# A change to a kernel

A Trainium2 kernel in raw Bass. Each change is traced through the code before it is run; then its result is given, and at the end why.

## The inputs

From the reference program:

~~~python
D_MODEL = 1024
BATCH = 1
SEQ = 256
DEPTH = 2
N_EVEN = (DEPTH + 1) // 2
N_ODD = DEPTH // 2
A_WIDTH = D_MODEL // 2
A_HEADS = 4
A_HEAD_DIM = A_WIDTH // A_HEADS
MLSTM_CHUNK = 128
CONV_WIDTH = 5
B_WIDTH = D_MODEL - A_WIDTH
B_GROUPS = 4
B_GROUP_DIM = B_WIDTH // B_GROUPS
SGU_CHUNK = 128
AB_IN = 4 * A_WIDTH + 4 * A_HEADS + 2 * B_WIDTH
C_HEADS = 16
C_NOPE = 64
C_ROPE = 32
C_V = 64
Q_LORA = 384
KV_LORA = 256
C_IN = Q_LORA + KV_LORA + C_ROPE
ROPE_BASE = 10000.0
Q_BLOCK = 128
D_FF = 4 * D_MODEL
EPS = 1e-6
DEPTH_2 = 1
N_HEADS = 16
HEAD_DIM = D_MODEL // N_HEADS
N_MIXERS = 2
CHUNK = 64
LEFT_CHUNKS = 8
BAND = (LEFT_CHUNKS + 1) * CHUNK
REL_CLIP = 128
N_REL = (CHUNK - 1) + REL_CLIP + 1
D_FF_2 = int(math.ceil(D_MODEL * 8 / 3 / 256) * 256)
N_A_LAYERS = (DEPTH_2 + N_MIXERS - 1) // N_MIXERS
RMS_EPS = 1e-6
_drawn_inputs = setup_inputs
def setup_inputs(seed=0):
    out = dict(first_inputs(seed))
    for name, value in second_inputs(seed + 1).items():
        if name != "x":
            out[name + "_2"] = value
    return out
def setup_inputs(seed=0):
    import zlib
    import numpy as np
    out = dict(_drawn_inputs(seed))
    spreads = {}
    factors = {'ab_norm': 2.903,
     'ab_head_g': 7.141,
     'ab_v_g': 7.022,
     'ab_bs': 7.614,
     'c_norm': 8.0,
     'c_q_g': 8.0,
     'c_kv_g': 8.0,
     'g_pre_mix_2': 3.263,
     'g_post_mix_2': 3.514,
     'g_pre_ffn_2': 3.67,
     'g_post_ffn_2': 4.847}
    for name, (base, spread) in spreads.items():
        noise = np.random.default_rng([zlib.crc32(name.encode()), seed]).standard_normal(out[name].shape)
        drawn = base * np.exp(spread * noise) if base else spread * noise
        out[name] = __import__('jax').numpy.asarray(drawn.astype(out[name].dtype))
    for name, factor in factors.items():
        out[name] = (out[name] * factor).astype(out[name].dtype)
    return out
~~~

## The kernel

This version passes the check below. Parts that the changes do not touch are left out, as marked.

~~~python
import math
from contextlib import ExitStack
import concourse.bass as bass
import numpy as np
from concourse import mybir
F32 = mybir.dt.float32
F32R = mybir.dt.float32r
I32 = mybir.dt.int32
ALU = mybir.AluOpType
ACT = mybir.ActivationFunctionType
AX = mybir.AxisListType
P = 128
D = 1024
KB = D // P
S = 256
TB = S // P
# ... lines 17 to 23 left out
C_H, C_NOPE, C_ROPE, C_V = 16, 64, 32, 64
C_QK = C_NOPE + C_ROPE
HALF = C_ROPE // 2
Q_LORA, KV_LORA = 384, 256
C_IN = Q_LORA + KV_LORA + C_ROPE
# ... lines 29 to 39 left out
P_QK, P_VA, P_VB, P_U, P_OA, P_AOUT = 0, 4, 6, 8, 10, 12
# ... lines 41 to 43 left out
P_UKV = P_UQ + 3
P_COUT = P_UKV + 2
P_FFN1 = P_COUT + 4
P_V2 = P_FFN1 + 2 * FC
P_QK2 = P_V2 + 4
P_O2 = P_QK2 + 8
P_GLU = P_O2 + 4
PIECES = P_GLU + 3 * GC
QK_ORDER = (0, 2, 1, 3)
# ... lines 53 to 61 stand in the diff
VEC = {"ab_norm": 0, "ab_head_g": 8, "ab_bs": 12, "c_norm": 16, "c_q_g": 24, "c_kv_g": 27,
       "ffn_norm": 29, "g_pre_mix_2": 45, "g_pre_ffn_2": 53, "final_norm": 61, "ab_conv": 69}
# ... lines 64 to 76 stand in the diff
X_AT = {"ffn0": 0, "c": 4, "ffn1": 8, "fin": 12, "pre": 16, "glu": 20, "out": 24}
XN_AT = {T_AMIX: 0, T_LAT: 2}
ACC_AT = (0, 3, 6, 9, 12, 14)
PAIRS = {t: (2, 3, 0, 1) if t == T_AMIX else tuple(range(T_BANKS[t])) for t in range(len(T_BANKS))}
# ... lines 81 to 86 left out
def build(nc, d, out):
    ctx = ExitStack()
    with ctx:
        def sb(name, shape, dt=F32):
            return ctx.enter_context(nc.sbuf_tensor(name, shape, dt))
        def sem(name):
            return ctx.enter_context(nc.semaphore(name))
        psum = ctx.enter_context(nc.psum_tensor("psum", [P, 8, 512], F32))
# ... lines 95 to 97 left out
        x = sb("x", [P, TB, D])
        xn = sb("xn", [P, TB, D])
        h_both = sb("h_both", [P, KB, 2, S], F32R)
        h_hi, h_lo = h_both[:, :, 0, :], h_both[:, :, 1, :]
        junk = sb("junk", [P, D])
# ... lines 103 to 106 left out
        ident = sb("ident", [P, P])
# ... lines 108 to 116 left out
        n_stat = sum(v[1] for v in JOBS.values())
# ... lines 118 to 180 left out
        taps = xn
# ... lines 182 to 188 left out
        q_tok = cc(TB, C_H * C_QK)
        kfT = cc(C_H, S)
        qfT = cc(C_H, S)
        v_tok = cc(TB, D)
        prob = cc(3, 2 * S)
        krr = cc(TB, C_QK)
        krs = cc(TB, C_ROPE)
        krT = cc(S)
        nmax = cc(2, C_H)
# ... lines 198 to 204 stand in the diff
        v2 = c2(TB, D)
        s2 = c2(2, 3 * P)
        prob2 = c2(4, 3 * P)
        def probT_of(h):
# ... lines 209 to 213 left out
        fin_row = c2(D)
        pm_row = c2(D)
        pf_row = c2(D)
        first_half = sem("first_half")
        arrived = [sem(f"arrived{i}") for i in range(RING)]
        hi_ready = sem("hi_ready")
        lo_ready = sem("lo_ready")
        hi_half = sem("hi_half")
        lo_half = sem("lo_half")
# ... lines 223 to 248 left out
        ss_act = sem("ss_act")
# ... lines 250 to 254 left out
        h_hi_ready = sem("h_hi_ready")
# ... lines 256 to 291 left out
        trig_ready = sem("trig_ready")
# ... lines 293 to 299 left out
        krT_ready = sem("krT_ready")
# ... lines 301 to 303 left out
        evac_k2 = sem("evac_k2")
        evac_vc = sem("evac_vc")
        evac_vc1 = sem("evac_vc1")
        evac_q = sem("evac_q")
# ... lines 308 to 312 left out
        latent_read = sem("latent_read")
        k_made = sem("k_made")
        at_s, at_max, at_exp, at_norm, at_pt, at_ptsb, at_pv = [
# ... lines 316 to 330 left out
        for first, c0 in ((P_VA, 1024), (P_OA, 1536), (P_U, w_uv0), (P_VB, w_uv0 + B_W)):
# ... lines 332 to 366 left out
        def t_base(t):
            return sum(T_BANKS[:t])
# ... lines 369 to 374 left out
        def bank(b, n=1):
            return psum[:, b:b + n, :].rearrange("p b c -> p (b c)")
# ... lines 377 to 416 left out
        def _(sp):
            def load(n, slot, src, wide=PIECE, a=None):
                if not (isinstance(n, int) and n < RING):
                    sp.wait_ge(lo_ready, n - RING + 1)
# ... lines 421 to 452 left out
            sp.dma_start(halves[:, 0:KB // 2, :], SRC[P_QK][:, 0:KB // 2, :]).then_inc(first_half, 16)
            sp.dma_start(halves[:, KB // 2:, :], SRC[P_QK][:, KB // 2:, :]).then_inc(arrived[0], 16)
# ... lines 455 to 488 left out
        def _(pool):
# ... lines 490 to 496 left out
            pool.affine_select(out=ident[:, :], in_=ident[:, :], compare_op=ALU.not_equal, fill=1.0, base=0,
# ... lines 498 to 503 left out
            def rms(name):
                c0, n, w = JOBS[name]
                if name in SS_ACT:
                    pool.wait_ge(ss_act, SS_ACT.index(name) + 1)
# ... lines 508 to 513 left out
            rms("ab0")
            rms("ab1")
# ... lines 516 to 550 left out
            c0 = JOBS["vb"][0]
# ... lines 552 to 556 left out
            pool.tensor_tensor(vb[:, :, :], vb[:, :, :], vg_row.unsqueeze(1).to_broadcast([P, TB, B_W]),
                               ALU.mult).then_inc(vbn_ready, 1)
            rms("ha")
            rms("ffn00")
# ... lines 561 to 567 stand in the diff
                pool.wait_ge(rstd_ready, JOB_AT[f"cq{tb}"] + 1)
                pool.tensor_scalar(q_scale[:, tb:tb + 1], rstd[:, cq:cq + 1], float(C_QK) ** -0.5, rstd[:, c:c + 1],
                                   ALU.mult, ALU.mult).then_inc(q_scaled, 1)
            pool.wait_ge(krT_ready, 1)
            pool.dma_start(kfT[C_NOPE:C_QK, 0:C_H, :],
                           krT[C_NOPE:C_QK, :].unsqueeze(1).to_broadcast([C_ROPE, C_H, S])).then_inc(kfT_rope, 16)
            for name in ("ffn10", "ffn11", "fin0", "fin1", "pre0", "pre1"):
                if name == "ffn10":
                    pool.wait_ge(at_pv[0], C_H)
# ... lines 577 to 585 left out
            def rms_halves(name, i):
                c0, _, w = JOBS[name]
                pool.wait_ge(ss_act, SS_ACT.index(f"{name}h") + 1)
                step(pool.tensor_scalar(msq_h[:, i:i + 1], ssq_h[:, i:i + 1], 1.0 / w, EPS, ALU.mult, ALU.add))
                pool.wait_ge(ss_act, SS_ACT.index(name) + 1)
# ... lines 591 to 601 left out
        def _(act):
# ... lines 603 to 607 left out
            def hi(n):
# ... lines 609 to 613 left out
                for dst, src in zip(views(n, w_hi, False), views(n, raw, True)):
                    ins = act.activation(dst, src, ACT.Copy)
                ins.then_inc(hi_ready, 1)
            def hi_quarter(n, c):
# ... lines 618 to 621 left out
                ins = act.activation(w_hi[:, n % RING, cs], raw[:, n % RING, cs], ACT.Copy)
                if c == 3:
                    ins.then_inc(hi_ready, 1)
            def hi_loop(n0, i):
# ... lines 626 to 628 left out
                act.activation(w_hi[:, slot, :], raw[:, slot, :], ACT.Copy).then_inc(hi_ready, 1)
            def turn(t, *part_of):
                part_of = part_of or (None,)
                for at, q in list(enumerate(PAIRS[t]))[slice(*part_of)]:
# ... lines 633 to 639 left out
                    ins.then_inc(h_hi_ready, 1)
            def mix_hi(t, q, pv, b):
                act.wait_ge(pv, 4 * q + 4)
                act.activation(mix_part(t, q, h_hi, g_hi), blocks(b), ACT.Copy).then_inc(h_hi_ready, 1)
            sums = [0]
            def squares(src, c, scale=1.0, to=ssq):
                if sums[0]:
                    act.wait_ge(ss_act, sums[0])
                sums[0] += 1
                act.activation(junk[:, 0:src.shape[-1]], src, ACT.Square, scale=scale,
                               accum_out=to[:, c:c + 1]).then_inc(ss_act, 1)
# ... lines 651 to 654 left out
            def row_out(n, b):
                act.wait_ge(row_spread, n + 1)
                act.activation(r_row[:, :], bank(b)[:, 0:S], ACT.Copy).then_inc(row_ready, 1)
            def rs(name, i=0):
                c = JOBS[name][0] + i
                return rstd[:, c:c + 1]
# ... lines 661 to 663 left out
            act.activation(cols[:, 0:KB], bank(0)[:, 0:KB], ACT.Copy).then_inc(cols_ready, 1)
            act.wait_ge(cols_ready, 1)
            for c in range(2):
# ... lines 667 to 669 left out
                act.activation(w_hi[:, 0, cs], raw[:, 0, cs], ACT.Copy).then_inc((hi_half, hi_ready)[c], 1)
# ... lines 671 to 683 left out
            act.activation(cols[:, KB:], bank(3)[:, KB:VECS], ACT.Copy).then_inc(cols_ready, 1)
# ... lines 685 to 706 left out
            act.wait_ge(rstd_ready, JOB_AT["ab1"] + 1)
# ... lines 708 to 719 left out
            act.activation(a_col[:, :, :], tc[:, 0], ACT.Copy).then_inc(gcols_ready, 1)
            act.activation(e_col[:, :, :], tc[:, 1], ACT.Exp, scale=-1.0).then_inc(gcols_ready, 1)
            act.wait_ge(gcols_ready, 2)
            def decay_of(u):
# ... lines 724 to 727 left out
                for s0, (c0, c1) in enumerate([((0, 256), (256, 384)), ((0, 128), (128, 384))][back]):
                    ins = act.activation(w[:, c0:c1], w[:, c0:c1], ACT.Exp, bias=a_col[:, s0, at:at + 1], scale=-1.0)
# ... lines 730 to 734 left out
            for tb in range(TB):
                act.activation(vb[:, tb, :], bank(tb), ACT.Gelu_apprx_tanh, scale=rs(f"ab{tb}"))\
# ... lines 737 to 744 left out
            for tb in range(TB):
                act.activation(u_act[:, tb, :], bank(6 + tb), ACT.Gelu_apprx_tanh, scale=rs(f"ab{tb}"))\
# ... lines 747 to 751 left out
            for tb in range(TB):
                act.activation(oa[:, tb, :], bank(tb), ACT.Sigmoid, scale=rs(f"ab{tb}")).then_inc(evac_oa, 1)
# ... lines 754 to 761 left out
            def ffn(first, hb, t, jobs, x_at, between=None):
# ... lines 763 to 765 left out
                def hidden(c, r):
                    act.wait_ge(mul_out, hb + c + 1)
                    act.activation(g_hi[:, r, :], g_mul[:, r, :], ACT.Copy).then_inc(g_hi_ready, 1)
# ... lines 769 to 786 left out
            ffn(P_FFN0, 0, T_FFN0, ("ffn00", "ffn01"), X_AT["ffn0"], sines)
            turn(T_C)
            hi(P_CIN + RING - 1)
            squares_x(("c0", "c1"), X_AT["c"], (3, 4))
            act.wait_ge(rstd_ready, JOB_AT["c1"] + 1)
# ... lines 792 to 799 stand in the diff
                    for k in ks:
                        b, at = LATENT_AT[k]
                        ins = act.activation(h_hi[:, k, tb * P:(tb + 1) * P],
                                             bank(b)[:, at + tb * P:at + (tb + 1) * P], ACT.Copy,
                                             scale=gain(T_LAT, k))
                    ins.then_inc(h_hi_ready, 1)
            def turn_latent_kv():
                act.wait_ge(turned, turned_base(T_LAT + 1))
                for k in LATENT_KV:
                    b, at = LATENT_AT[k]
                    ins = act.activation(h_hi[:, k, :], bank(b)[:, at:at + S], ACT.Copy, scale=gain(T_LAT, k))
                ins.then_inc(h_hi_ready, 1)
# ... lines 812 to 817 left out
            def q_out(j):
                act.wait_ge(piece_used, P_UQ + j + 1)
                act.wait_ge(q_scaled, 2)
                for tb in range(TB):
                    ins = act.activation(q_tok[:, tb, j * 512:(j + 1) * 512], bank(UQ_BANKS[j] + tb), ACT.Copy,
                                         scale=q_scale[:, tb:tb + 1])
                ins.then_inc(evac_q, 1)
# ... lines 825 to 831 stand in the diff
                hi(P_UQ + j + RING)
            def k_out(j):
                act.wait_ge(k_made, j + 1)
                act.activation(kfT[0:C_NOPE, 8 * j:8 * j + 8:2, :],
                               bank((6, 2)[j], 2)[0:C_NOPE, :].rearrange("p (h t) -> p h t", h=4), ACT.Copy)\
                    .then_inc(evac_k, 1)
            def qf_out(n):
                act.wait_ge(qf_turned, n + 1)
                act.activation(qfT[0:C_QK, 2 * n:2 * n + 2, :],
                               bank(QF_BANKS[n])[0:C_QK, :].rearrange("p (h t) -> p h t", h=2), ACT.Copy)\
                    .then_inc(qf_ready, 1)
            k_out(0)
            act.activation(junk[:, 512:513], mone[:, 0:1], ACT.Exp)
            hi_quarter(P_COUT + 1, 0)
            hi_quarter(P_COUT + 1, 1)
            k_out(1)
# ... lines 848 to 854 stand in the diff
            ins.then_inc(evac_vc1, 1)
            def exp_c(h):
                act.wait_ge(at_max[0], h + 1)
# ... lines 858 to 863 left out
            def copy_pc(h):
                act.wait_ge(at_pt[0], h + 1)
                if h >= 4:
# ... lines 867 to 882 stand in the diff
            ffn(P_FFN1, FC, T_FFN1, ("ffn10", "ffn11"), X_AT["ffn1"])
            turn(T_2)
            hi(P_V2 + RING - 1)
            squares_x(("fin0", "fin1"), X_AT["fin"], (3, 4))
            hi(P_V2 + RING)
            squares_x(("pre0", "pre1"), X_AT["pre"])
            for n in range(2):
# ... lines 890 to 893 left out
                for tb in range(TB):
                    act.activation(v2[:, tb, n * 512:(n + 1) * 512], bank(2 * n + tb), ACT.Copy,
# ... lines 896 to 899 left out
            def copy_pt(h):
                act.wait_ge(at_pt[1], h + 1)
                if h >= 4:
                    act.wait_ge(at_pv[1], h - 3)
                act.activation(probT_of(h)[:, 0:3 * P], bank(4 + h % 2)[:, 0:3 * P], ACT.Copy).then_inc(at_ptsb[1], 1)
            def exp2(h):
# ... lines 906 to 908 left out
                for qb, (c0, c1) in enumerate(((0, P), (P, 3 * P))):
                    ins = act.activation(prob2[:, h % 4, c0:c1], s2[:, h % 2, c0:c1], ACT.Exp, scale=-1.0,
                                         bias=nmax2[:, qb, h:h + 1], accum_out=psm2[:, qb, h:h + 1])
                ins.then_inc(at_exp[1], 1)
            for j in range(8):
# ... lines 914 to 919 left out
                if j in (5, 7):
                    mix_hi(T_2MIX, (j - 5) // 2, at_pv[1], OUT2[(j - 5) // 2])
                if j < 7:
                    hi(P_QK2 + j + RING)
            for p in range(6, H2 // 2 + 1):
# ... lines 925 to 931 left out
                if p == 7:
                    mix_hi(T_2MIX, 2, at_pv[1], OUT2[2])
# ... lines 934 to 936 left out
            mix_hi(T_2MIX, 3, at_pv[1], OUT2[3])
            hi(P_O2 + RING)
            def squares_0(stage, job, pre):
                act.wait_ge(acc_part, ACC_AT[stage] + 1)
                squares(bank(0, 2), JOBS[job][0], pre)
            def squares_1(stage, last, job, pre, i, half):
                if half == 0:
                    act.wait_ge(acc_part, ACC_AT[stage] + 2)
                    squares(bank(2), i, pre, ssq_h)
# ... lines 946 to 948 left out
            def turn_glu(tb):
                for q in range(KB // 2):
# ... lines 951 to 955 left out
                    ins.then_inc(h_hi_ready, 1)
# ... lines 957 to 970 left out
            def glu_hi(c, r):
                act.wait_ge(mul_out, hb + c + 1)
                act.activation(g_hi[:, r, :], g_mul[:, r, :], ACT.Copy).then_inc(g_hi_ready, 1)
# ... lines 974 to 998 left out
        def _(dve):
# ... lines 1000 to 1004 left out
            def lo(n):
                if n >= PIECES:
                    return
                dve.wait_ge(hi_ready, n + 1)
                for dst, src, high in zip(views(n, w_lo, False), views(n, raw, True), views(n, w_hi, False)):
                    ins = dve.tensor_tensor(dst, src, high, ALU.subtract)
                ins.then_inc(lo_ready, 1)
            def lo_quarter(n, c):
                if c == 0:
                    dve.wait_ge(hi_ready, n + 1)
                cs = slice(c * width(n) // 4, (c + 1) * width(n) // 4)
                ins = dve.tensor_tensor(w_lo[:, n % RING, cs], raw[:, n % RING, cs], w_hi[:, n % RING, cs],
                                        ALU.subtract)
                if c == 3:
                    ins.then_inc(lo_ready, 1)
            def lo_loop(n0, i):
                slot = n0 % RING
                dve.wait_ge(hi_ready, n0 + 1 + 6 * i)
                dve.tensor_tensor(w_lo[:, slot, :], raw[:, slot, :], w_hi[:, slot, :], ALU.subtract)\
                    .then_inc(lo_ready, 1)
            def turn(t, *part_of):
                part_of = part_of or (None,)
                for at, q in list(enumerate(PAIRS[t]))[slice(*part_of)]:
                    dve.wait_ge(h_hi_ready, t_base(t) + at + 1)
# ... lines 1029 to 1034 left out
            def rs(name, i=0):
                c = JOBS[name][0] + i
                return rstd[:, c:c + 1]
# ... lines 1038 to 1073 left out
            for c in range(2):
                turn(T_AB, 2 * c, 2 * c + 2)
                cs = slice(c * PIECE // 2, (c + 1) * PIECE // 2)
                dve.wait_ge((hi_half, hi_ready)[c], 1)
                dve.tensor_tensor(w_lo[:, 0, cs], raw[:, 0, cs], w_hi[:, 0, cs], ALU.subtract)\
                    .then_inc((lo_half, lo_ready)[c], 1)
# ... lines 1080 to 1086 left out
            rs_wait("ab1")
# ... lines 1088 to 1116 left out
            def qk_out(j):
                dve.wait_ge(piece_used, P_QK + j + 1)
# ... lines 1119 to 1217 left out
            c1 = JOBS["ha"][0]
            dve.tensor_reduce(ssq[:, c1:c1 + 8], sq_g, AX.X, ALU.add).then_inc(ss_dve, 1)
# ... lines 1220 to 1223 left out
            for tb in range(TB):
                dve.tensor_tensor(xn[:, tb, 0:A_W], hsum[:, tb, :], oa[:, tb, :], ALU.mult).then_inc(xn_ready, 1)
# ... lines 1226 to 1284 left out
            ffn(P_FFN0, 0, T_C, ("ffn00", "ffn01"), 1, tables)
            dve.memset(krr[:, :, 0:C_NOPE], 0.0).then_inc(krr_zero, 1)
            lo(P_CIN - 1 + RING)
            def rope(first, second, out_lo, out_hi, cos, sin, t):
                dve.tensor_tensor(t[0], first, cos, ALU.mult)
                dve.tensor_tensor(t[1], second, sin, ALU.mult)
                dve.tensor_tensor(t[2], first, sin, ALU.mult)
# ... lines 1292 to 1298 stand in the diff
                    for k in ks:
                        b, at = LATENT_AT[k]
                        ins = dve.scalar_tensor_tensor(
                            out=h_lo[:, k, tb * P:(tb + 1) * P], in0=bank(b)[:, at + tb * P:at + (tb + 1) * P],
                            scalar=gain(T_LAT, k), in1=h_hi[:, k, tb * P:(tb + 1) * P], op0=ALU.mult,
                            op1=ALU.subtract)
                    ins.then_inc(h_lo_ready, 1)
            def turn_latent_kv():
                dve.wait_ge(h_hi_ready, t_base(T_LAT + 1))
                for k in LATENT_KV:
                    b, at = LATENT_AT[k]
                    ins = dve.scalar_tensor_tensor(
                        out=h_lo[:, k, :], in0=bank(b)[:, at:at + S],
                        scalar=gain(T_LAT, k), in1=h_hi[:, k, :], op0=ALU.mult, op1=ALU.subtract)
                ins.then_inc(h_lo_ready, 1)
            dve.wait_ge(cin_half, 1)
            dve.tensor_copy(xn[:, 0, 0:Q_LORA], bank(0)[:, 0:Q_LORA]).then_inc(xn_ready, 1)
            lo(P_CIN + RING)
# ... lines 1317 to 1325 stand in the diff
            turn_latent_q(1)
            lo(P_CIN + 1 + RING)
            latent_kv(1)
            dve.wait_ge(latent_read, 2)
            dve.wait_ge(trig_ready, 1)
            rope(krs[:, :, 0:HALF], krs[:, :, HALF:], krr[:, :, C_NOPE:C_NOPE + HALF], krr[:, :, C_NOPE + HALF:],
                 trig[:, 0], trig[:, 1], rk).then_inc(krr_ready, 1)
# ... lines 1333 to 1336 left out
            qv = q_tok[:, :, :].rearrange("p t (h e) -> p t h e", h=C_H)
            cs = [trig[:, i].unsqueeze(2).to_broadcast([P, TB, C_H, HALF]) for i in range(2)]
            dve.wait_ge(evac_q, 3)
            for tb in range(TB):
                rope(qv[:, tb, :, C_NOPE:C_NOPE + HALF], qv[:, tb, :, C_NOPE + HALF:],
                     qv[:, tb, :, C_NOPE:C_NOPE + HALF], qv[:, tb, :, C_NOPE + HALF:],
                     cs[0][:, tb], cs[1][:, tb], [t[:, tb] for t in rp]).then_inc(q_roped, 1)
            def k_out(j):
                dve.wait_ge(evac_k, j + 1)
                dve.tensor_copy(kfT[0:C_NOPE, 8 * j + 1:8 * j + 8:2, :],
                                bank((6, 2)[j], 2)[C_NOPE:P, :].rearrange("p (h t) -> p h t", h=4)).then_inc(evac_k2, 1)
            def qf_out(n):
                dve.wait_ge(qf_turned, n + 1)
                dve.tensor_copy(qfT[0:C_QK, 2 * n:2 * n + 2, :],
                                bank(QF_BANKS[n])[0:C_QK, :].rearrange("p (h t) -> p h t", h=2))\
                    .then_inc(qf_even, 1)
            dve.wait_ge(piece_used, P_UKV + 1)
            for half in range(TB):
                ins = dve.tensor_copy(v_tok[:, half, 0:512], bank(half))
            ins.then_inc(evac_vc, 1)
            k_out(0)
# ... lines 1358 to 1364 stand in the diff
                dve.tensor_tensor(mix_part(t, q, h_lo, g_lo), blocks(b), mix_part(t, q, h_hi, g_hi), ALU.subtract)\
                    .then_inc(h_lo_ready, 1)
            def head_max(h):
# ... lines 1368 to 1373 left out
                for qb, part in enumerate(parts):
                    ins = dve.tensor_scalar(part, part, inv[:, qb, h:h + 1], None, ALU.mult)
                ins.then_inc(at_norm[layer], 1)
# ... lines 1377 to 1393 stand in the diff
            seam(2, P_COUT + 3, T_FFN1)
            ffn(P_FFN1, FC, T_2, ("ffn10", "ffn11"), 3)
            lo(P_V2 + RING - 1)
            dve.wait_ge(rows2_loaded, 48)
            for tb in range(TB):
                rs_wait(f"fin{tb}")
                for half in range(2):
                    cs = slice(half * 512, (half + 1) * 512)
                    dve.scalar_tensor_tensor(out=x[:, tb, cs], in0=x[:, tb, cs], scalar=rs(f"fin{tb}"),
                                             in1=fin_row[:, cs], op0=ALU.mult, op1=ALU.mult).then_inc(x_ready, 1)
            rs_wait("pre1")
            c0, c1 = JOBS["fin0"][0], JOBS["pre0"][0]
            dve.tensor_tensor(r_both[:, :], rstd[:, c0:c0 + TB], rstd[:, c1:c1 + TB], ALU.mult)\
# ... lines 1407 to 1413 left out
            def bias_max(h):
# ... lines 1415 to 1417 left out
                for qb, (c0, c1, last) in enumerate(((0, P, P - 1), (P, 3 * P, S - 1))):
                    ins = dve.tensor_tensor_reduce(s2[:, h % 2, c0:c1], bank(2 + h % 2)[:, c0:c1],
# ... lines 1420 to 1424 left out
            for j in range(8):
# ... lines 1426 to 1437 left out
                if j in (5, 7):
                    mix_lo(T_2MIX, (j - 5) // 2, OUT2[(j - 5) // 2])
# ... lines 1440 to 1447 left out
            mix_lo(T_2MIX, 2, OUT2[2])
            mix_lo(T_2MIX, 3, OUT2[3])
            lo(P_O2 + RING)
            def add_normed(tb, job):
                rs_wait(job)
                for half in range(2):
                    cs = slice(half * 512, (half + 1) * 512)
                    dve.scalar_tensor_tensor(out=x[:, tb, cs], in0=xn[:, tb, cs], scalar=rs(job),
                                             in1=x[:, tb, cs], op0=ALU.mult, op1=ALU.add).then_inc(x_ready, 1)
            def post_norm_0(job, pre, row):
                dve.wait_ge(ss_act, SS_ACT.index(job) + 1)
# ... lines 1459 to 1461 left out
            def weigh_1(job, pre, row, half):
                dve.wait_ge(ss_act, SS_ACT.index(job + ("h", "")[half]) + 1)
# ... lines 1464 to 1466 left out
            def turn_glu(tb):
                for q in range(KB // 2):
                    dve.wait_ge(h_hi_ready, t_base(T_GLU) + tb * KB // 2 + q + 1)
# ... lines 1470 to 1529 left out
        def _(pe):
            def product(dst, stat, mov, first, last, shared=False):
                pe.matmul(dst, stat[0], mov[0], start=first, stop=False, skip_group_check=shared)
                pe.matmul(dst, stat[0], mov[1], start=False, stop=False, skip_group_check=shared)
                return pe.matmul(dst, stat[1], mov[0], start=False, stop=last, skip_group_check=shared)
            def h_block(k, tb=None, t=None):
                if tb is None:
                    return h_hi[:, k, :], h_lo[:, k, :]
                if t == T_2MIX:
                    return [mix_part(t, k // 2, a, b)[:, k % 2, tb * P:(tb + 1) * P]
                            for a, b in ((h_hi, g_hi), (h_lo, g_lo))]
                return h_hi[:, k, tb * P:(tb + 1) * P], h_lo[:, k, tb * P:(tb + 1) * P]
            def split(n):
                pe.wait_ge(lo_ready, n + 1)
# ... lines 1544 to 1570 left out
            def h_wait(t, k):
                pe.wait_ge(h_lo_ready, t_base(t) + PAIRS[t].index(k // 2) + 1)
            def stationary_slice(slot, t, b, i, between=None, first_use=False):
                wh = w_hi[:, slot, :].rearrange("p (k c) -> p k c", k=KB)
                wl = w_lo[:, slot, :].rearrange("p (k c) -> p k c", k=KB)
                f = i // 2
                for k in range((i % 2) * KB // 2, (i % 2 + 1) * KB // 2):
                    if first_use and f == 0 and k % 2 == 0:
                        h_wait(t, k)
# ... lines 1580 to 1589 left out
            def stationary_both(slot, b):
                wh = w_hi[:, slot, :].rearrange("p (k c) -> p k c", k=KB)
                wl = w_lo[:, slot, :].rearrange("p (k c) -> p k c", k=KB)
# ... lines 1593 to 1600 left out
            def stationary_seam(slot, t, b, x_at):
                wh = w_hi[:, slot, :].rearrange("p (k c) -> p k c", k=KB)
                wl = w_lo[:, slot, :].rearrange("p (k c) -> p k c", k=KB)
                for q in range(KB // 2):
                    h_wait(t, 2 * q)
# ... lines 1606 to 1613 left out
            def moving_slice(first, j, banks, i, t=None, half=None):
                if i == 0:
                    split(first + j)
                wh, wl = part(w_hi, first + j, 4), part(w_lo, first + j, 4)
                tb = i // 2
                if t is not None and tb == 0:
                    h_wait(t, 4 * j + 2 * (i % 2))
# ... lines 1621 to 1629 left out
            def out_cols(act_of, n_slot, tb, h, first, last):
                wh = w_hi[:, n_slot, :].rearrange("p (k c) -> p k c", k=2)
                wl = w_lo[:, n_slot, :].rearrange("p (k c) -> p k c", k=2)
                for k in range(2):
                    ins = product(bank(2 * tb + h), act_of(k, tb),
                                  (wh[:, k, h * 512:(h + 1) * 512], wl[:, k, h * 512:(h + 1) * 512]),
# ... lines 1636 to 1662 left out
            def mixed(t, j):
                k0 = 2 * PAIRS[t][j]
                return lambda k, tb: h_block(k0 + k, tb, t)
            def mixed_wait(first, t, j):
                split(first + j)
                h_wait(t, 2 * PAIRS[t][j])
# ... lines 1669 to 1684 left out
            pe.transpose(bank(0)[:, 0:KB], vecs[0:KB, :], ident[0:KB, 0:KB]).then_inc(vecs_turned, 1)
            warm(3)
            turn(T_AB)
            warm(8)
            pe.wait_ge(cols_ready, 1)
# ... lines 1690 to 1706 stand in the diff
            for k in range(KB):
                ins = product(bank(7)[0:3 * QUAD + A_H, 0:S],
                              (gw_hi[:, k, 0:3 * QUAD + A_H], gw_lo[:, k, 0:3 * QUAD + A_H]), h_block(k),
                              k == 0, k == KB - 1)
            ins.then_inc(gates_done, 1)
            pe.wait_ge(ws_loaded, 16)
            for g in range(B_G):
                pe.transpose(bank(1)[:, g * P:(g + 1) * P], ws_raw[:, g, :], ident[:, :])
            pe.wait_ge(vecs_loaded, 16 * (len(VEC) - 1))
            pe.transpose(bank(3)[:, 0:VECS], vecs[:, :], ident[0:VECS, 0:VECS]).then_inc(vecs_turned, 1)
            split(P_QK + 1)
            stationary((P_QK + 1) % RING, T_AB, QK_ORDER[1])
            split(P_QK + 2)
            pe.wait_ge(cols_ready, 2)
            stationary((P_QK + 2) % RING, T_AB, QK_ORDER[2])
            split(P_QK + 3)
            stationary((P_QK + 3) % RING, T_AB, QK_ORDER[3])
            pe.wait_ge(rows_ready, 1)
            pe.wait_ge(row_ready, 1)
            for q, rows in enumerate((a_row, mt_row)):
                for tb in range(TB):
                    at = (2 * q + tb) * ROWS
                    ins = pe.transpose(bank(6)[:, at:at + ROWS], rows[0:ROWS, tb * P:(tb + 1) * P],
                                       ident[0:ROWS, 0:ROWS])
# ... lines 1731 to 1804 left out
            def ffn(first, hb, t, x_at, x_next):
                split(first)
                stationary_seam(first % RING, t, 4, x_at)
                def chunk(c, j, i):
                    n = first + 1 + 2 * j
                    split(n + 12 * i)
# ... lines 1811 to 1813 left out
                    split(n + 1 + 12 * i)
# ... lines 1815 to 1825 left out
                split(n)
# ... lines 1827 to 1829 left out
            def turn_latent(tb, k0, k1):
                pe.wait_ge(xn_ready, XN_AT[T_LAT] + (2 if k0 else 0) + tb + 1)
                for k in range(k0, k1):
                    b, at = LATENT_AT[k]
                    ins = pe.transpose(bank(b)[:, at + tb * P:at + (tb + 1) * P], xn[:, tb, k * P:(k + 1) * P],
                                       ident[:, :])
                    if k in (0, 2) or tb == TB - 1 and k == k1 - 1:
                        ins.then_inc(turned, 1)
            def latent_wait(n):
                pe.wait_ge(h_lo_ready, t_base(T_LAT) + n + 1)
            def latent_in(j, tb):
                n, (k0, k1) = P_CIN + j, ((0, 3), (3, 6), (6, 8))[j]
                wh, wl = part(w_hi, n, k1 - k0), part(w_lo, n, k1 - k0)
                for k in range(k0, k1):
                    if j == 1 and tb == 1 and k == k0 + 1:
# ... lines 1845 to 1852 stand in the diff
            latent_in(0, 0)
            turn_late(X_AT["c"])
            latent_in(0, 1).then_inc(piece_used, 1)
            split(P_CIN + 1)
            latent_in(1, 0)
            split(P_CIN + 2)
# ... lines 1859 to 1861 left out
            for j in range(3):
                n = P_UQ + j
                split(n)
                wh, wl = part(w_hi, n, 3), part(w_lo, n, 3)
                if j:
# ... lines 1867 to 1880 stand in the diff
                        if j == 0 and k < 2:
                            latent_wait(2 * tb + k)
                        ins = product(bank(UQ_BANKS[j] + tb), h_block(k, tb), (wh[:, k, :], wl[:, k, :]),
                                      k == 0, k == 2)
                ins.then_inc(piece_used, 1)
            def qf_wait(n):
                if n % 2:
                    pe.wait_ge(qf_ready, n // 2 + 1)
                else:
                    pe.wait_ge(qf_even, n // 2 + 1)
            def qf_turn(n):
                for i in range(2):
                    h = 2 * n + i
                    for tb in range(TB):
                        at = i * S + tb * P
                        ins = pe.transpose(bank(QF_BANKS[n])[0:C_QK, at:at + P],
                                           q_tok[:, tb, h * C_QK:(h + 1) * C_QK], ident[:, :])
                ins.then_inc(qf_turned, 1)
            latent_wait(2 * TB)
            pe.wait_ge(krT_ready, 1)
            for j in range(2):
                n = P_UKV + j
                split(n)
                wh, wl = part(w_hi, n, 2), part(w_lo, n, 2)
                pe.wait_ge(evac_q, 2 + j)
                for pair in range(4):
                    hs = slice(pair * P, (pair + 1) * P)
                    for k in range(2):
                        ins = product(bank((6, 2)[j], 2)[:, pair * S:(pair + 1) * S],
                                      (wh[:, k, hs], wl[:, k, hs]), h_block(3 + k), k == 0, k == 1)
                ins.then_inc(k_made, 1)
                if j == 1:
                    pe.wait_ge(q_roped, 2)
                    pe.wait_ge(evac_vc, 1)
# ... lines 1915 to 1932 stand in the diff
                    pe.wait_ge(at_exp[0], h - 1)
                for qb in range(2):
                    ins = pe.matmul(bank(6 + h % 2)[:, qb * S:(qb + 1) * S], qfT[0:C_QK, h, qb * P:(qb + 1) * P],
                                    kfT[0:C_QK, h, :], start=True, stop=True)
                ins.then_inc(at_s[0], 1)
            def c_turn(h):
                pe.wait_ge(at_norm[0], h + 1)
                if h == 0:
                    pe.wait_ge(evac_k2, 2)
                if h >= 2:
                    pe.wait_ge(at_ptsb[0], h - 1)
                for kb in range(2):
                    for qb in range(2):
                        at = kb * S + qb * P
                        ins = pe.transpose(bank(2 + h % 2)[:, at:at + P],
                                           prob[:, h % 3, qb * S + kb * P:qb * S + (kb + 1) * P], ident[:, :])
                ins.then_inc(at_pt[0], 1)
            def c_pv(h):
# ... lines 1951 to 1955 left out
                if h % 4 == 1 and h >= 8:
                    h_wait(T_CMIX, 2 * (h // 4 - 2))
                c0 = (h // 2 % 2) * S
                for kb in range(2):
                    for g in (h - 1, h):
                        rows = slice(C_V * (g % 2), C_V * (g % 2 + 1))
                        ins = pe.matmul(psum[rows, 4 + g // 4 % 2, c0:c0 + S], v_tok[:, kb, g * C_V:(g + 1) * C_V],
# ... lines 1963 to 1973 stand in the diff
                cs = slice(h * 512, (h + 1) * 512)
                for k in ks:
                    ins = product(bank(2 * tb + h), h_block(2 * j + k, tb), (wh[:, k, cs], wl[:, k, cs]),
                                  j == 0 and k == 0, False)
                return ins
            def c_fill(i):
                if i < 9:
                    return
                j, q = (i - 9) // 4, (i - 9) % 4
# ... lines 1983 to 1990 stand in the diff
                    c_out(j, 0, q)
            for i in range(C_H + 3):
                if i < C_H:
                    c_scores(i)
                c_fill(i)
                if 0 <= i - 2 < C_H:
                    c_turn(i - 2)
                if 0 <= i - 3 < C_H:
                    c_pv(i - 3)
                c_late(i)
# ... lines 2001 to 2003 left out
            mixed_wait(P_COUT, T_CMIX, 3)
            out_seam(mixed(T_CMIX, 3), (P_COUT + 3) % RING, X_AT["ffn1"])
# ... lines 2006 to 2017 left out
            def scores2(p):
# ... lines 2019 to 2024 left out
                for qb, (c0, c1) in enumerate(((0, P), (P, 3 * P))):
                    for g in range(2):
                        rows = slice(HD2 * g, HD2 * (g + 1))
                        ins = pe.matmul(bank(2 + g)[:, c0:c1], qT2[rows, p, qb * P:(qb + 1) * P],
                                        kT2[rows, p, 0:c1 - c0], start=True, stop=True)
                        if qb:
                            ins.then_inc(at_s[1], 1)
            def turn2(p):
                for h in (2 * p, 2 * p + 1):
# ... lines 2034 to 2036 left out
                    for b in range(3):
                        ins = pe.transpose(bank(4 + h % 2)[:, b * P:(b + 1) * P],
                                           prob2[:, h % 4, b * P:(b + 1) * P], ident[:, :])
                    ins.then_inc(at_pt[1], 1)
            def pv2(p):
# ... lines 2042 to 2045 left out
                heads = [(h, psum[HD2 * (h % 2):HD2 * (h % 2 + 1), OUT2[p // 2], c0:c0 + S])
# ... lines 2047 to 2049 left out
                for h, out_h in heads:
                    pe.matmul(out_h[:, P:S], v2[:, 1, h * HD2:(h + 1) * HD2], probT_of(h)[:, S:3 * P],
                              start=False, stop=True).then_inc(at_pv[1], 1)
# ... lines 2053 to 2081 left out
            h_wait(T_2MIX, 2)
# ... lines 2083 to 2114 left out
            wh = w_hi[:, P_GLU % RING, :].rearrange("p (k c) -> p k c", k=KB)
            wl = w_lo[:, P_GLU % RING, :].rearrange("p (k c) -> p k c", k=KB)
            for q in range(KB // 2):
                pe.wait_ge(h_lo_ready, t_base(T_GLU) + KB // 2 + q + 1)
# ... lines 2119 to 2183 left out
~~~

## The check

Each version is built for the chip and then run in the instruction-level simulator with its race detector on. The run must end, and the outputs must be finite and agree with the reference within bounds. A version can fail by a data race, a semaphore race, a deadlock, NaN or inf, wrong values, a read of memory that it has not written, or a refusal by the build. The simulator fills memory that was never written with NaN and refuses most reads of bytes that still belong to an earlier tile.

## Change 1, to the kernel above

~~~diff
--- before.py
+++ after.py
@@ -53,9 +53,10 @@
 T_AB, T_AMIX, T_FFN0, T_C, T_LAT, T_CMIX, T_FFN1, T_2, T_2MIX, T_GLU = range(10)
 T_BANKS = [4, 4, 4, 4, 2 * TB + 1, 4, 4, 4, 4, 4]
 DIRECT = (T_CMIX, T_2MIX)
-QF_BANKS = (0, 1, 6, 7, 0, 1, 0, 1)
+QF_BANKS = (0, 1, 0, 1, 0, 1, 0, 1)
+QF_STEPS = {0: 2, 1: 3, 3: 4, 5: 5, 7: 6, 8: 7}
 LATENT_Q, LATENT_KV = ((0,), (1, 2)), (3, 4)
-LATENT_AT = ((4, 0), (5, 0), (5, S), (4, S), (6, 0))
+LATENT_AT = ((4, 0), (5, 0), (5, S), (4, S), (5, 0))
 UQ_BANKS = (6, 0, 2)
 OUT2 = (0, 1, 6, 7)
 T_BLOCKS = [8, 8, 8, 8, 5, 8, 8, 8, 8, 8]
@@ -64,13 +65,13 @@
 VECS = 69 + TAPS * KB
 JOBS = {}
 for _name, _n, _w in [("ab0", 1, D), ("ab1", 1, D), ("vb", 8, 128), ("ha", 8, 128), ("ffn00", 1, D), ("ffn01", 1, D),
-                      ("c0", 1, D), ("c1", 1, D), ("cq0", 1, Q_LORA), ("ckv0", 1, KV_LORA),
-                      ("cq1", 1, Q_LORA), ("ckv1", 1, KV_LORA), ("ffn10", 1, D),
+                      ("c0", 1, D), ("c1", 1, D), ("ckv0", 1, KV_LORA), ("cq0", 1, Q_LORA),
+                      ("ckv1", 1, KV_LORA), ("cq1", 1, Q_LORA), ("ffn10", 1, D),
                       ("ffn11", 1, D), ("fin0", 1, D), ("fin1", 1, D), ("pre0", 1, D), ("pre1", 1, D),
                       ("pm0", 1, D), ("pm1", 1, D), ("glu0", 1, D), ("glu1", 1, D), ("pf0", 1, D), ("pf1", 1, D)]:
     JOBS[_name] = (sum(v[1] for v in JOBS.values()), _n, _w)
 JOB_AT = {name: i for i, name in enumerate(JOBS)}
-SS_ACT = ["ab0", "ab1", "ffn00", "ffn01", "c0", "c1", "cq0", "ckv0", "cq1", "ckv1", "ffn10", "ffn11", "fin0", "fin1",
+SS_ACT = ["ab0", "ab1", "ffn00", "ffn01", "c0", "c1", "ckv0", "cq0", "ckv1", "cq1", "ffn10", "ffn11", "fin0", "fin1",
           "pre0", "pre1", "pm0", "pm1h", "pm1", "glu0", "glu1", "pf0", "pf1h", "pf1"]
 SQUARED = ("ffn00", "ffn01", "ffn10", "ffn11")
 SS_DVE = ["vb", "ha"]
@@ -198,7 +199,7 @@
         psm = cc(2, C_H)
         pinv = cc(2, C_H)
         rp = [xn[:, :, i * S:(i + 1) * S].rearrange("p t (h e) -> p t h e", h=C_H) for i in range(4)]
-        rk = [junk[:, i * 32:(i + 1) * 32].rearrange("p (t e) -> p t e", t=TB) for i in range(4)]
+        rk = [junk[:, Q_LORA + i * 32:Q_LORA + (i + 1) * 32].rearrange("p (t e) -> p t e", t=TB) for i in range(4)]
         c2 = Carve()
         qT2 = c2(8, S)
         kT2 = c2(8, S)
@@ -561,7 +562,7 @@
             rms("ffn01")
             pool.wait_ge(rel_built, 1)
             pool.dma_start(rel_dram.ap(), rel_ext[:, :]).then_inc(rel_stored, 16)
-            for name in ("c0", "c1", "cq0", "ckv0", "cq1", "ckv1"):
+            for name in ("c0", "c1", "ckv0", "cq0", "ckv1", "cq1"):
                 rms(name)
             for tb in range(TB):
                 cq, c = JOBS[f"cq{tb}"][0], JOBS[f"c{tb}"][0]
@@ -792,8 +793,8 @@
             hi(P_CIN + RING)
             def squares_latent(tb):
                 act.wait_ge(xn_ready, XN_AT[T_LAT] + tb + 1)
-                for name, c0, w in (("cq", 0, Q_LORA), ("ckv", Q_LORA, KV_LORA)):
-                    squares(bank(2 * tb, 2)[:, c0:c0 + w], JOBS[f"{name}{tb}"][0], rs(f"c{tb}"))
+                for name, b, w in (("ckv", 1, KV_LORA), ("cq", 0, Q_LORA)):
+                    squares(bank(2 * tb + b)[:, 0:w], JOBS[f"{name}{tb}"][0], rs(f"c{tb}"))
             def turn_latent_q(tb):
                 for n, ks in enumerate(LATENT_Q):
                     act.wait_ge(turned, turned_base(T_LAT) + 2 * tb + n + 1)
@@ -825,7 +826,7 @@
             q_out(0)
             hi(P_UQ + RING)
             act.wait_ge(krr_turned, 1)
-            act.activation(krT[C_NOPE:C_QK, :], psum[C_NOPE:C_QK, 7, 0:S], ACT.Copy).then_inc(krT_ready, 1)
+            act.activation(krT[C_NOPE:C_QK, :], psum[C_NOPE:C_QK, 4, 0:S], ACT.Copy).then_inc(krT_ready, 1)
             turn_latent_kv()
             for j in range(1, 3):
                 q_out(j)
@@ -848,7 +849,6 @@
             qf_out(1)
             hi_quarter(P_COUT + 1, 2)
             hi_quarter(P_COUT + 1, 3)
-            qf_out(3)
             act.wait_ge(piece_used, P_UKV + 2)
             for half in range(TB):
                 ins = act.activation(v_tok[:, half, 512:], bank(4 + half), ACT.Copy)
@@ -867,16 +867,16 @@
                     act.wait_ge(at_pv[0], h - 3)
                 act.activation(probT_of(h), bank(2 + h % 2), ACT.Copy).then_inc(at_ptsb[0], 1)
             for i in range(C_H + 2):
+                if i >= 2:
+                    copy_pc(i - 2)
                 if i < C_H:
                     exp_c(i)
-                if i in (1, 2):
-                    qf_out(2 * i + 3)
-                if i >= 2:
-                    copy_pc(i - 2)
+                if QF_STEPS.get(i, 0) % 2:
+                    qf_out(QF_STEPS[i])
                 if 6 <= i < 10:
                     hi_quarter(P_COUT + 2, i - 6)
-                if i % 4 == 3 and i >= 7:
-                    mix_hi(T_CMIX, (i - 7) // 4, at_pv[0], 4 + (i - 7) // 4 % 2)
+                if i % 4 == 2 and i >= 6 and i < C_H:
+                    mix_hi(T_CMIX, i // 4 - 1, at_pv[0], 4 + (i // 4 - 1) % 2)
             mix_hi(T_CMIX, 3, at_pv[0], 5)
             for j in range(3):
                 hi(P_COUT + j + RING)
@@ -1292,7 +1292,6 @@
                 step(dve.tensor_tensor(t[3], second, cos, ALU.mult))
                 dve.tensor_tensor(out_lo, t[0], t[1], ALU.subtract)
                 return dve.tensor_tensor(out_hi, t[2], t[3], ALU.add)
-            kr = psum[:, :, :].rearrange("p (t b) c -> p t (b c)", b=2)[:, 0:TB, Q_LORA + KV_LORA:C_IN]
             def turn_latent_q(tb):
                 for n, ks in enumerate(LATENT_Q):
                     dve.wait_ge(h_hi_ready, t_base(T_LAT) + 2 * tb + n + 1)
@@ -1317,9 +1316,10 @@
             turn_latent_q(0)
             def latent_kv(tb):
                 rs_wait(f"ckv{tb}")
-                dve.tensor_scalar(xn[:, tb, Q_LORA:Q_LORA + KV_LORA], bank(2 * tb, 2)[:, Q_LORA:Q_LORA + KV_LORA],
+                dve.tensor_scalar(xn[:, tb, Q_LORA:Q_LORA + KV_LORA], bank(2 * tb + 1)[:, 0:KV_LORA],
                                   rs(f"c{tb}"), rs(f"ckv{tb}"), ALU.mult, ALU.mult).then_inc(xn_ready, 1)
-                dve.tensor_scalar(krs[:, tb, :], kr[:, tb, :], rs(f"c{tb}"), None, ALU.mult).then_inc(latent_read, 1)
+                dve.tensor_scalar(krs[:, tb, :], bank(2 * tb + 1)[:, KV_LORA:KV_LORA + C_ROPE], rs(f"c{tb}"), None,
+                                  ALU.mult).then_inc(latent_read, 1)
             dve.wait_ge(piece_used, P_CIN + 3)
             dve.tensor_copy(xn[:, 1, 0:Q_LORA], bank(2)[:, 0:Q_LORA]).then_inc(xn_ready, 1)
             latent_kv(0)
@@ -1358,7 +1358,6 @@
             qf_out(0)
             lo_quarter(P_COUT, 0)
             k_out(1)
-            qf_out(2)
             lo_quarter(P_COUT, 1)
             def mix_lo(t, q, b):
                 dve.wait_ge(h_hi_ready, t_base(t) + q + 1)
@@ -1377,17 +1376,17 @@
             for i in range(C_H + 1):
                 if i < C_H:
                     head_max(i)
-                if i in (5, 6):
-                    lo_quarter(P_COUT, i - 3)
                 if i >= 1:
                     h = i - 1
                     normalise(h, 0, psm, pinv, [prob[:, h % 3, qb * S:(qb + 1) * S] for qb in range(2)])
-                if i in (1, 2):
-                    qf_out(2 * i + 2)
+                if i in QF_STEPS and QF_STEPS[i] % 2 == 0:
+                    qf_out(QF_STEPS[i])
+                if i % 4 == 3 and i >= 7:
+                    mix_lo(T_CMIX, (i - 7) // 4, 4 + (i - 7) // 4 % 2)
+                if i in (5, 6):
+                    lo_quarter(P_COUT, i - 3)
                 if 7 <= i < 15:
                     lo_quarter(P_COUT + 1 + (i - 7) // 4, (i - 7) % 4)
-                if i % 4 == 0 and i >= 8:
-                    mix_lo(T_CMIX, (i - 8) // 4, 4 + (i - 8) // 4 % 2)
             mix_lo(T_CMIX, 3, 5)
             for j in range(2):
                 lo(P_COUT + j + RING)
@@ -1690,17 +1689,21 @@
             wh = w_hi[:, 0, :].rearrange("p (k c) -> p k c", k=KB)
             wl = w_lo[:, 0, :].rearrange("p (k c) -> p k c", k=KB)
             for g in range(2):
-                if g == 0:
-                    pe.wait_ge(lo_half, 1)
-                else:
-                    split(P_QK)
-                for f in range(2):
-                    for k in range(4 * g, 4 * g + 4):
-                        if f == 0 and k % 2 == 0:
-                            h_wait(T_AB, k)
-                        ins = product(bank(0)[:, f * S:(f + 1) * S],
-                                      (wh[:, k, f * P:(f + 1) * P], wl[:, k, f * P:(f + 1) * P]),
-                                      h_block(k), k == 0 and f == 0, k == KB - 1, True)
+                for term in range(3):
+                    if term == 0:
+                        pe.wait_ge((hi_half, hi_ready)[g], 1)
+                        pe.wait_ge(h_hi_ready, t_base(T_AB) + 2 * g + 2)
+                    if term == 2:
+                        pe.wait_ge((lo_half, lo_ready)[g], 1)
+                    for f in range(2):
+                        for k in range(4 * g, 4 * g + 4):
+                            if term == 1 and f == 0 and k % 2 == 0:
+                                h_wait(T_AB, k)
+                            ins = pe.matmul(bank(0)[:, f * S:(f + 1) * S],
+                                            (wl if term == 2 else wh)[:, k, f * P:(f + 1) * P],
+                                            (h_lo if term == 1 else h_hi)[:, k, :],
+                                            start=term == 0 and f == 0 and k == 0,
+                                            stop=term == 2 and k == KB - 1, skip_group_check=True)
             ins.then_inc(piece_used, 1)
             spread_row(0, 6)
             pe.wait_ge(gw_ready, 1)
@@ -1845,8 +1848,8 @@
                         turn_latent(0, 0, 3)
                     if tb == 0:
                         h_wait(T_C, k)
-                    for c0, c1 in ((0, 512), (512, C_IN)):
-                        ins = product(bank(2 * tb, 2)[:, c0:c1], h_block(k, tb),
+                    for b, c0, c1 in ((0, 0, Q_LORA), (1, Q_LORA, C_IN)):
+                        ins = product(bank(2 * tb + b)[:, 0:c1 - c0], h_block(k, tb),
                                       (wh[:, k - k0, c0:c1], wl[:, k - k0, c0:c1]), k == 0, k == KB - 1)
                 return ins
             split(P_CIN)
@@ -1867,14 +1870,13 @@
                     pe.wait_ge(latent_read, j)
                 for tb in range(TB):
                     if j == 1 and tb == 1:
+                        turn_latent(0, 3, 5)
+                        turn_latent(1, 3, 5)
                         pe.wait_ge(krr_ready, 1)
                         pe.wait_ge(krr_zero, 1)
-                        pe.wait_ge(evac_q, 1)
                         for t in range(TB):
-                            ins = pe.transpose(psum[0:C_QK, 7, t * P:(t + 1) * P], krr[:, t, :], ident[:, :])
+                            ins = pe.transpose(psum[0:C_QK, 4, t * P:(t + 1) * P], krr[:, t, :], ident[:, :])
                         ins.then_inc(krr_turned, 1)
-                        turn_latent(0, 3, 5)
-                        turn_latent(1, 3, 5)
                     for k in range(3):
                         if j == 0 and tb == 0 and k == 2:
                             turn_latent(1, 0, 3)
@@ -1915,18 +1917,14 @@
                     qf_turn(0)
                     qf_turn(1)
                 for tb in range(TB):
-                    if j == 1 and tb == 1:
-                        pe.wait_ge(evac_k2, 1)
-                        qf_turn(2)
-                        qf_turn(3)
                     for k in range(2):
                         ins = product(bank((0, 4)[j] + tb), h_block(3 + k, tb), (wh[:, k, 512:], wl[:, k, 512:]),
                                       k == 0, k == 1)
                 ins.then_inc(piece_used, 1)
             pe.wait_ge(kfT_rope, 16)
             def c_scores(h):
-                if h < 2:
-                    qf_wait(2 + h)
+                if h == 0:
+                    pe.wait_ge(evac_k2, 1)
                 if h % 2 == 0:
                     qf_wait(h // 2)
                 if h >= 2:
@@ -1963,11 +1961,10 @@
                                         probT_of(g)[:, kb * S:(kb + 1) * S], start=kb == 0, stop=kb == 1)
                         if kb:
                             ins.then_inc(at_pv[0], 1)
-            def c_late(h):
-                if h in (1, 2):
-                    for n in (2 * h + 2, 2 * h + 3):
-                        qf_wait(n - (4, 2)[h - 1])
-                        qf_turn(n)
+            def c_late(i):
+                if i in QF_STEPS:
+                    qf_wait(QF_STEPS[i] - 2)
+                    qf_turn(QF_STEPS[i])
             def c_out(j, tb, h, ks=(0, 1)):
                 wh = w_hi[:, (P_COUT + j) % RING, :].rearrange("p (k c) -> p k c", k=2)
                 wl = w_lo[:, (P_COUT + j) % RING, :].rearrange("p (k c) -> p k c", k=2)
@@ -1983,8 +1980,8 @@
                 if q == 0:
                     mixed_wait(P_COUT, T_CMIX, j)
                 if i == 9:
-                    for n in range(4, 8):
-                        qf_wait(n)
+                    qf_wait(6)
+                    qf_wait(7)
                 if j < 2:
                     c_out(j, 0, q // 2, (q % 2,))
                 else:
~~~

### Trace

1. The hunks in order.
- `QF_BANKS` uses banks 0/1 only. `QF_STEPS` is new. `LATENT_AT[4]` moves to bank 5 column 0.
- `JOBS` and `SS_ACT` put ckv before cq. `rk` moves to junk columns 384..511. The Pool `rms` order follows.
- ACT: squares take ckv from bank 2tb+1, then cq from bank 2tb. `krT` is read from bank 4. Prelude `qf_out(3)` goes. The attention loop is reordered.
- DVE: the `kr` view goes, `latent_kv` reads bank 2tb+1, prelude `qf_out(2)` goes, and the loop is reordered.
- PE: the first QK product is split by term, and the `latent_in` columns split at 384. The krr transposes go to bank 4 and lose the `evac_q` wait. qf turns 2 and 3 move into the loop. The waits of `c_scores` and `c_late` change, as do those before `c_out`.

2. First product. For g=0, term 0 reads `w_hi` of k 0..3, columns 0..1023 of slot 0; `hi_half` is incremented after that half. `h_hi_ready >= 2g+2` covers pairs 0,1 and then 2,3. Term 1 adds `h_wait(T_AB, k)` for `h_lo`, and term 2 waits for `lo_half` or `lo_ready`. The terms are hi·hi, hi·lo and lo·hi, as in `product`. Only g=0, f=0, k=0 has start, so f=1 finds clear bits and overwrites, which is the first idiom of the Trainium skill's PSUM page. Is the first write to bank 0 now too early, before DVE has read T_AB blocks for `h_lo`? It would matter if the T_AB transposes used bank 0. PE issues `turn(T_AB)` before `pe.wait_ge(cols_ready, 1)`, and bank 0 then still holds the transposed vecs that ACT copies to `cols`, so those blocks stand elsewhere. The helper that names the banks is left out; the order supports this reading.

3. CIN layout. Bank 2tb gets 384 columns and bank 2tb+1 gets 672-384 = 288, each with its own start at k=0. Both fit in 512. DVE copies bank 0 columns 0:384, squares read 0:256 and 0:384, and krs reads 256:288 of bank 2tb+1, so every slice agrees. ACT squares cq0 in bank 0 while DVE may run `latent_kv(0)` in bank 1: different banks, no collision.

4. Job order. ACT issues ckv0, cq0, ckv1, cq1. `SS_ACT`, `JOBS` and the Pool loop agree, so each `ss_act` and `rstd_ready` count names the right column. `q_scale` waits for `JOB_AT[cq]+1`, which comes later than c. Nothing printed takes an adjacent range across cq and ckv.

5. Junk. `rope` on DVE now waits only through ckv1, while cq1 may still write junk 0:384. `rk` is 384 + 4·32 = 512, so it occupies 384..511. The earlier c squares used all 1024 columns but precede ckv0 through the `ss_act` chain. The later one-column Exp is at 512. Disjoint.

6. Does PE overwrite bank 0 or 2 before the cq squares have read it? UQ j=1 writes banks 0,1 after `latent_read >= 1`, and j=2 writes banks 2,3 after `latent_read >= 2`. These used to cover cq because ckv followed it. Now they do not, and the removed `evac_q >= 1`, which reached cq1 through `q_scaled`, is gone too. What remains is UQ j=0: it waits `latent_wait(0..3)`, thus `h_lo_ready` after ACT `turn_latent_q(0)` and `(1)`. If `squares_latent(tb)` is issued before `turn_latent_q(tb)` on ACT, a strict FIFO queue by the skill's TensorE page, the semaphore of the later activation covers the cq read, just as one increment covers two activations in `q_out`. The call lines 812 to 817 are left out. The definitions stand in that order, but the point stays open for cq1.

7. Banks 4 and 5. k0 is at (4,0) and k1, k2 are in bank 5. At j=1, tb=1 the kv transposes write (4,256) and (5,0), after j=0's `latent_wait(3)`, so both ACT and DVE have read k0..k2. `xn_ready` must reach 5 and 6: the counts after base 2 are q0=3, q1=4, kv0=5, kv1=6. The krr transposes then write (4,0:256). ACT waits for `krr_turned` before it reads bank 4, and by then the kv transposes, earlier on PE, are complete. DVE follows through `h_hi_ready`. V products for j=1 write banks 4,5 after `latent_wait(4)` and `krT_ready`. The dropped `evac_q` wait guarded bank 7, no longer used here; UKV j=0 waits `evac_q >= 2` before banks 6,7.

8. qf traffic. Turns 0,1 write banks 0,1 after `evac_vc`. Steps: i=0 turns 2 after `qf_wait(0)`, i=1 turns 3, i=3 turns 4, i=5 turns 5, i=7 turns 6, i=8 turns 7. Evens increment `qf_even` on DVE and odds `qf_ready` on ACT, with threshold n//2+1 in both. Scores need n=2 at h=4, n=3 at 6, n=4 at 8, n=5 at 10, n=6 at 12 and n=7 at 14, all later than their turns. `c_fill(9)` waits for 6 and 7, both fourth increments, before banks 0,1 are reused.

9. Scores h=0,1 write banks 6,7, which held k heads of j=0. `evac_k2 >= 1` follows DVE's read, itself after ACT's `evac_k` 1. Heads 8 onward of `kfT` need `evac_k2` 2, taken in `c_turn(0)` at i=2. Banks 2,3 are covered by the same wait.

10. Deadlock trips. i=0: DVE `head_max(0)` then `qf_out(2)`; PE needs only `qf_even` 1. i=1: ACT `exp_c(1)`, then `qf_out(3)`; PE reaches `c_late(1)` after scores 1. i=2: ACT `copy_pc(0)` precedes `exp_c(2)`. `c_turn(0)` needs `at_norm` 1 from DVE i=1, which needs exp 0, and scores 2 need `at_exp` 1, so no cycle. In general `copy_pc(i-2)` needs `c_turn(i-2)`, after scores i with `at_exp >= i-1`, made at ACT trip i-2. i=8: ACT `qf_out(7)` waits for `c_late(8)`, and PE there needs exp 6, norm of head 6 and turn 5, all earlier.

11. Mix. ACT i=6,10,14 gives q=0,1,2. `at_pv` 4, 8, 12 come from `c_pv(3)`, `(7)`, `(11)` at PE i=6, 10, 14, whose last copies are at ACT i=5, 9, 13. DVE i=7,11,15 gives q=0,1,2 and the same banks 4,5,4. PE `c_pv(9)` at i=12 and `c_pv(13)` at i=16 wait for mix 0 and 1. `c_fill` at 9, 13, 17 finds `lo_quarter` finished at 6, 10, 14. It closes.

12. Every printed chain closes. The riskiest access is UQ j=2's write of bank 2 against the cq1 square. The closing line is `latent_wait(2 * tb + k)` through ACT's FIFO, given the natural call order in the omitted lines. The second risk is the bank use of the early first product. The relocated `rk` fits the same earlier handoff. The forecast is a pass, with a race as the main alternative.

Verdict before the run: it passes the check (chance of passing: 79 in 100).

### Result

The version passed the check.

## Why change 1 passed

A near version failed with a data race:

~~~text
RaceCondition: Single-core race (core 0)
WRITE(junk) without proper synchronization with prior op WRITE(junk) which is Activation instruction #179, but this WRITE is only synchronized with Activation instructions through #178.
Prior Instruction I-919 : ACT Activation wait:S[ss_act]>=9 out=[dt.float32@junk_set:[[1024, 128], [1, 384]], dt.float32@ssq_set+25:[[38, 128], [1, 1]]] in=[dt.float32@psum_set+1024:[[4096, 128], [1, 384]], 0, dt.float32@rstd_set+21:[[38, 128], [1, 1]], 0] func=ActivationFunctionType.Square  update:S[ss_act]++1
[cut]
~~~

From that version to this one:

~~~diff
--- before.py
+++ after.py
@@ -200,5 +200,5 @@
         pinv = cc(2, C_H)
         rp = [xn[:, :, i * S:(i + 1) * S].rearrange("p t (h e) -> p t h e", h=C_H) for i in range(4)]
-        rk = [junk[:, i * 32:(i + 1) * 32].rearrange("p (t e) -> p t e", t=TB) for i in range(4)]
+        rk = [junk[:, Q_LORA + i * 32:Q_LORA + (i + 1) * 32].rearrange("p (t e) -> p t e", t=TB) for i in range(4)]
         c2 = Carve()
         qT2 = c2(8, S)
~~~

The change puts the cq squares after the ckv squares on ACT. Before it, `rs_wait(f"ckv{tb}")` on DVE also covered cq1, whose square came earlier. Now the wait for ckv1 stops one square short, and `rope(..., rk)` on DVE can write `junk` while the cq1 square is still writing its 384 scratch columns.

The pass rests on `junk[:, Q_LORA + i * 32:...]`: four views of 32 columns at 384..511, beyond the square's 0..383. The ckv squares use 0..255, and the later one-column Exp writes column 512.

The near version kept the views at 0..127. Its message names the prior write: `[1, 384]` columns of `junk`, input at `psum_set+1024` (bank 2), sum to `ssq_set+25`, with `wait:S[ss_act]>=9`. Column 25 is cq1 in the new `JOBS`, and the tenth entry of `SS_ACT` is cq1. "Only synchronized with Activation instructions through #178" fits a wait that ends at ckv1, one before #179. The message cuts off the later write; it is likely the first multiply of `rope` into `rk[0]`. The deciding rule comes from the message and the code: overlapping writes by two engines need a wait that reaches the earlier one; disjoint columns of an SBUF buffer such as `junk` need none. The race on a chip was not run.

The trace in hindsight. The forecast was right. Step 5 decided it: it saw that `rope` waits "only through ckv1, while cq1 may still write junk 0:384" and placed `rk` at 384..511, the very pair the near version hit. Steps 6 and 12 lean on a false call order for the cq1 square. Before `rope`, DVE has already waited in its own `turn_latent_q(1)` for the increments of ACT's `turn_latent_q(1)`, yet the message says it is synchronized only through #178; so ACT issues `turn_latent_q(1)` before square #179, and `latent_wait(2 * tb + k)` does not cover the cq1 read of bank 2. That read must be ordered by another wait. Step 12 named the bank 2 write as the riskiest access and gave `rk` one sentence; the near run shows that `junk` was the tight spot. Step 2's place for the T_AB blocks and step 5's full width of the c squares rest on left-out lines. The pass settles for the checker that no race arises at these places, the bank 2 doubt included; it settles nothing about the chip.

To carry over. When jobs on one engine are reordered, find each consumer that waited for the formerly last job and check what that wait no longer covers, including scratch outputs such as `junk` that nobody reads.
